# A change to a kernel

A Trainium2 kernel in raw Bass. Each change is traced through the code before it is run; then its result is given, and at the end why.

## The inputs

From the reference program:

~~~python
D_MODEL = 1024
BATCH = 1
SEQ = 512
DEPTH = 1
RET_HEADS = 4
RET_DK = 64
RET_DV = 128
RET_CHUNK = 128
DSA_HEADS = 8
DSA_KV_HEADS = 2
DSA_HD = 64
IDX_HEADS = 8
IDX_HD = 64
TOPK_MAX = 256
Q_BLOCK = 128
N_EXPERTS = 32
TOP_K = 4
D_EXPERT = D_MODEL
SWIGLU_LIMIT = 7.0
SWIGLU_ALPHA = 1.702
MOE_BLOCK = 128
EPS = 1e-6
RET_W = RET_HEADS * RET_DV
DSA_W = DSA_HEADS * DSA_HD
MIX_W = RET_W + DSA_W
IN_SPLITS = (RET_HEADS * RET_DK,
             RET_HEADS * RET_DK,
             RET_W,
             RET_W,
             DSA_HEADS * DSA_HD,
             DSA_KV_HEADS * DSA_HD,
             DSA_KV_HEADS * DSA_HD,
             IDX_HEADS * IDX_HD,
             IDX_HD,
             IDX_HEADS)
IN_COLS = sum(IN_SPLITS)
kernel_name = 'hybrid_retention_dsa_moe_layer'
_drawn_inputs = setup_inputs
def setup_inputs(seed: int = 0) -> dict:
    key = jax.random.key(seed)
    ks = jax.random.split(key, 16)
    f32 = jnp.float32
    def nrm(k, shape, scale):
        return jax.random.normal(k, shape, f32) * scale
    return {
        'x': nrm(ks[0], (BATCH, SEQ, D_MODEL), 1.0),
        'c': nrm(ks[1], (BATCH, D_MODEL), 1.0),
        'ada_w': nrm(ks[2], (DEPTH, D_MODEL, 6 * D_MODEL), 0.5 * D_MODEL ** -0.5),
        'ada_b': nrm(ks[3], (DEPTH, 6 * D_MODEL), 0.02),
        'norm1_g': 1.0 + nrm(ks[4], (DEPTH, D_MODEL), 0.02),
        'w_in': nrm(ks[5], (DEPTH, D_MODEL, IN_COLS), D_MODEL ** -0.5),
        'mix_scale': 1.0 + nrm(ks[6], (DEPTH, MIX_W), 0.02),
        'w_o': nrm(ks[7], (DEPTH, MIX_W, D_MODEL), MIX_W ** -0.5),
        'norm2_g': 1.0 + nrm(ks[8], (DEPTH, D_MODEL), 0.02),
        'router_w': nrm(ks[9], (DEPTH, D_MODEL, N_EXPERTS), D_MODEL ** -0.5),
        'router_b': nrm(ks[10], (DEPTH, N_EXPERTS), 0.01),
        'w_gu': nrm(ks[11], (DEPTH, N_EXPERTS, D_MODEL, 2 * D_EXPERT), D_MODEL ** -0.5),
        'b_gu': nrm(ks[12], (DEPTH, N_EXPERTS, 2 * D_EXPERT), 0.01),
        'w_down': nrm(ks[13], (DEPTH, N_EXPERTS, D_EXPERT, D_MODEL), D_EXPERT ** -0.5),
        'b_down': nrm(ks[14], (DEPTH, N_EXPERTS, D_MODEL), 0.01),
        'final_g': 1.0 + nrm(ks[15], (D_MODEL,), 0.02),
    }
def setup_inputs(seed=0):
    import zlib
    import numpy as np
    out = dict(_drawn_inputs(seed))
    spreads = {}
    factors = {'norm1_g': 3.105,
     'mix_scale': 6.937,
     'norm2_g': 11.527,
     'router_b': 21.462,
     'b_gu': 43.538,
     'b_down': 180.167,
     'final_g': 22.802}
    for name, (base, spread) in spreads.items():
        noise = np.random.default_rng([zlib.crc32(name.encode()), seed]).standard_normal(out[name].shape)
        drawn = base * np.exp(spread * noise) if base else spread * noise
        out[name] = __import__('jax').numpy.asarray(drawn.astype(out[name].dtype))
    for name, factor in factors.items():
        out[name] = (out[name] * factor).astype(out[name].dtype)
    return out
~~~

## The kernel

This version passes the check below. Parts that the changes do not touch are left out, as marked.

~~~python
import math
from contextlib import ExitStack
import numpy as np
import concourse.bass as bass
from concourse import mybir
ALU = mybir.AluOpType
ACT = mybir.ActivationFunctionType
AX = mybir.AxisListType
F32 = mybir.dt.float32
F32R = mybir.dt.float32r
BF16 = mybir.dt.bfloat16
I32 = mybir.dt.int32
U32 = mybir.dt.uint32
P = 128
D = 1024
S = 512
T = S // P
# ... lines 18 to 23 left out
E = 32
K = 4
# ... lines 26 to 28 left out
CAP = P
BLOCKS = S // CAP
OVER = (S * K) // (CAP + 1)
ITEMS = E + OVER
# ... lines 33 to 37 left out
SLOT = 2048
SLOTS = 6
# ... lines 40 to 42 left out
GU, DN = 8, 4
CHUNKS = GU + DN
PARTS = 4
HALF = SLOT // 2
AHEAD = 4
# ... lines 48 to 70 left out
KEY_COLS = HD + IH
def parts_through(h):
# ... lines 73 to 79 stand in the diff
H_DVE = 5
def build(nc, x, c, ada_w, ada_b, norm1_g, w_in, mix_scale, w_o, norm2_g, router_w, router_b,
# ... lines 82 to 85 left out
    w_gu, b_gu, w_down, b_down = w_gu[0], b_gu[0], w_down[0], b_down[0]
    xn2_dram = nc.dram_tensor("xn2_rows", (S, D), F32, kind="Internal").ap()
# ... lines 88 to 93 stand in the diff
        def sb(name, shape, dt=F32):
            return ctx.enter_context(nc.sbuf_tensor(name, shape, dt))
        def sem(name):
            return ctx.enter_context(nc.semaphore(name))
        banks = ctx.enter_context(nc.psum_tensor("bank", [P, 4096], F32))
        bank = [banks[:, 512 * i:512 * i + 512] for i in range(8)]
        ring = sb("ring", [P, SLOTS * SLOT])
        xs = sb("xs", [P, T, D])
# ... lines 102 to 104 left out
        def view(at, *dims):
            n = int(np.prod(dims))
            assert at + n <= AREA, (at, dims)
            v = area[:, at:at + n]
            if len(dims) == 2:
                v = v.rearrange("p (a b) -> p a b", a=dims[0])
            if len(dims) == 3:
                v = v.rearrange("p (a b c) -> p a b c", a=dims[0], b=dims[1])
            return v
# ... lines 114 to 142 left out
        xn2 = view(0, T, D)
        rw = view(4096, KD, E)
        lgt = view(4352, T, E)
        isq = view(11264, 2 * K, P)
        isl = view(12288, 2 * K, P)
# ... lines 148 to 150 left out
        xg = view(16384, D)
        xgT = view(4608, KD, P)
        uc = view(11264, D)
        ys = view(12288, D)
        sg = view(13312, D)
        act = view(17408, D)
        g2_row = view(9216, D)
# ... lines 158 to 164 stand in the diff
        dist = sb("dist", [P, S])
        future = sb("future", [P, S])
        iota_p = dist[:, 0:P]
        after = dist[:, P:2 * P]
        vec_in = view(0, P)[0:72, :]
        eid = sb("eid", [P, 1])
        tok4 = sb("tok4", [P, T * K])
# ... lines 172 to 193 left out
        gates = sb("gates", [P, T, K])
# ... lines 195 to 199 left out
        over_i = sb("over_i", [1, 17], I32)
# ... lines 201 to 206 left out
        e_hi = sb("e_hi", [P, PARTS, SLOT], F32R)
        tail_at = area_at + (nc.sbuf_base - area_at) % 512
        e_lo_at = [nc.sbuf_base, nc.sbuf_base + 4 * SLOT, tail_at, tail_at + 4 * SLOT]
        e_lo = [nc.alloc_sbuf_tensor_at(f"e_lo{n}", [P, SLOT], F32R, offset=at) for n, at in enumerate(e_lo_at)]
# ... lines 211 to 215 left out
        ring_more = sb("ring_more", [P, 2 * SLOT])
# ... lines 217 to 220 left out
            ro = hT[:, 0:4, :].rearrange("p t (h e) -> p t h e", h=RH)
# ... lines 222 to 234 stand in the diff
        dstf, empty = routes[:, 1536:1584], routes[:, 1584:1632]
        dst_i, tok_i = routes[:, 1632:1680].bitcast(I32), routes[:, 1680:1736].bitcast(I32)
# ... lines 237 to 241 left out
        hi_ready, lo_ready, chunk_used = sem("hi_ready"), sem("lo_ready"), sem("chunk_used")
# ... lines 243 to 279 left out
        tables_ready, bias_in, bias_stored = sem("tables_ready"), sem("bias_in"), sem("bias_stored")
# ... lines 281 to 289 stand in the diff
        all_scattered = sem("all_scattered")
        last_rows_in = sem("last_rows_in")
        y_in = [sem(f"y_in{t}") for t in range(T)]
        gates_ready, gates_stored, gate_in = sem("gates_ready"), sem("gates_stored"), sem("gate_in")
        sum_stored, aidx_ready = sem("sum_stored"), sem("aidx_ready")
        last_root, out_ready, out_done = sem("last_root"), sem("out_ready"), sem("out_done")
        def slot(n):
            s = n % SLOTS
            return ring[:, s * SLOT:(s + 1) * SLOT]
# ... lines 299 to 331 left out
            def at(self, c):
                return self.n0 + c
# ... lines 334 to 338 left out
        class Later:
            def __init__(self, i):
                self.i = i
            def at(self, c):
                return self.i * CHUNKS + (c - DN)
            def raw_slot(self, c):
                return c % SLOTS
            def landed(self, c):
                s = c % SLOTS
                return raw_in[s], self.i * 32 + 16 * (c // SLOTS + (1 if s >= 4 else 0))
        def rows_of(t):
            rows = ring[:, t * K * D:(t + 1) * K * D] if t < T - 1 else ring_more[:]
# ... lines 351 to 355 left out
        def _(sp):
            sp.dma_start(cs[:], c.rearrange("o (p k) -> p (o k)", p=P)).then_inc(small_in, 16)
            sp.dma_start(vec_in[0:48, :], ada_b.rearrange("o (j p) -> (o j) p", p=P)).then_inc(small_in, 16)
            sp.dma_start(vec_in[48:56, :], norm1_g.rearrange("o (j p) -> (o j) p", p=P)).then_inc(small_in, 16)
            sp.dma_start(vec_in[56:64, :], norm2_g.rearrange("o (j p) -> (o j) p", p=P)).then_inc(small_in, 16)
            sp.dma_start(vec_in[64:72, :], mix_scale.rearrange("o (j p) -> (o j) p", p=P)).then_inc(small_in, 16)
            for t in range(T):
                sp.dma_start(xs[:, t, :], x[t * P:(t + 1) * P, :]).then_inc(x_in[t], 16)
            def load(n, dst, src):
                sp.dma_start(dst, src).then_inc(landed[n % SLOTS], 16)
# ... lines 366 to 369 left out
            def slot_free(n):
                which = SEQUENCE[n]
                if which == "A":
                    sp.wait_ge(ada_used, LOAD_A.index(n) + 1)
                elif which == "B":
                    sp.wait_ge(rest_used, LOAD_B.index(n) + 1)
                elif which == "W":
                    sp.wait_ge(w_lo_ready, parts_through(2 * LOAD_W.index(n) + 1))
# ... lines 378 to 408 left out
            def gu_chunk(period, c, e):
                s = period.raw_slot(c)
                sp.dma_start(raw(s), w_gu[e, c * P:(c + 1) * P, :]).then_inc(raw_in[s], 16)
            def down_chunk(period, c, q, e):
                s = period.raw_slot(c)
                src = w_down[e, 2 * q * P:(2 * q + 2) * P, :].rearrange("(p k) n -> p k n", k=2)
                sp.dma_start(raw(s).rearrange("p (k n) -> p k n", k=2), src).then_inc(raw_in[s], 16)
            def raw_free(period, c):
                sp.wait_ge(lo_ready, period.at(c) - (SLOTS - 1))
            def up_bias(e):
                for g in range(4):
                    sp.dma_start(bias_g[32 * g:32 * g + 3, :], bias_g_dram[g, e, :, :]).then_inc(g_rows_in, 16)
            def opening(i, e):
                period = Opening(i)
                for c in range(GU):
                    if c == 6:
                        if i == 0:
                            sp.wait_ge(bias_stored, 16)
                        else:
                            sp.wait_ge(chunk_used, period.at(0) - (CHUNKS - 1))
# ... lines 429 to 431 left out
                    elif c == 0:
                        sp.wait_ge(rest_used, 2 * KD)
                    elif 2 <= c < 5:
                        sp.wait_ge(wo_used, c - 1)
                    elif c == 5:
                        sp.wait_ge(dve_full, D_["o31"] + 1)
# ... lines 438 to 448 left out
            def closing(i, e_before):
                period = Later(i)
                for q in range(DN):
                    raw_free(period, q)
                    down_chunk(period, q, q, e_before)
            sp.wait_ge(act_taken, A_RV + 2 * T)
            for g in range(4):
                rows = slice(32 * g, 32 * g + 32)
                sp.dma_start(b_raw[rows, 0:512], b_gu[:, 512 * g:512 * g + 512]).then_inc(bias_in, 16)
            opening(0, 0)
# ... lines 459 to 464 stand in the diff
                e_first = sp.value_load(over_i[0:1, 0:1], min_val=0, max_val=E - 1)
                opening(E, e_first)
                with sp.Fori(E + 1, ITEMS) as i:
                    e = sp.value_load(over_i[0:1, bass.ds(i - E, 1)], min_val=0, max_val=E - 1)
                    e_before = sp.value_load(over_i[0:1, bass.ds(i - (E + 1), 1)], min_val=0, max_val=E - 1)
# ... lines 470 to 475 stand in the diff
            for n in range(2 * T):
                t, cols = n // 2, half_cols(n)
                sp.wait_ge(out_ready, n + 1)
                sp.dma_start(out[t * P:(t + 1) * P, cols], xs[:, t, cols]).then_inc(out_done, 16)
            sp.wait_ge(out_done, 16 * 2 * T)
        @block.gpsimd
        def _(pool):
            steps = [0]
            def done(ins):
                steps[0] += 1
                ins.then_inc(pool_step, 1)
                pool.wait_ge(pool_step, steps[0])
            done(nc.gpsimd.memset(ones[:], 1.0))
            done(nc.gpsimd.memset(epsc[:], EPS))
            done(nc.gpsimd.memset(future[:], 0.0))
# ... lines 491 to 507 left out
            for g in range(4):
                at = (2 * D, 2 * D + 512, 5 * D, 5 * D + 512)[g]
# ... lines 510 to 519 left out
            done(nc.gpsimd.affine_select(out=after, in_=ones[:], compare_op=ALU.is_gt, fill=0.0, base=0,
                                         pattern=[[1, P]], channel_multiplier=-1))
# ... lines 522 to 527 stand in the diff
                pool.dma_start(g_dram[g // 2:g // 2 + 1, (g % 2) * 512:(g % 2) * 512 + 512],
                               g_vals[32 * g:32 * g + 1, :]).then_inc(g_stored, 16)
# ... lines 530 to 537 left out
            for g in range(4):
                pool.dma_start(b_down_cols[32 * g:32 * g + 32, :],
                               b_down[:, 256 * g:256 * g + 256]).then_inc(b_down_in, 16)
            pool.wait_ge(bias_in, 16 * 4)
            done(nc.gpsimd.tensor_scalar(b_raw[64:128, :], b_raw[64:128, :], 1.0, None, ALU.add))
# ... lines 543 to 549 left out
            pool.dma_start(g2_row, g_dram[1].partition_broadcast(P)).then_inc(last_rows_in, 16)
            pool.dma_start(fg_row, final_g.partition_broadcast(P)).then_inc(last_rows_in, 16)
            for t in range(T):
# ... lines 553 to 555 left out
                pool.dma_start(sum_dram[t * P:(t + 1) * P, :], xs[:, t, :]).then_inc(sum_stored, 16)
            pool.wait_ge(xn2_stored, 16 * T)
            last_token, last_row = pool.to_reg(S - 1), pool.to_reg(S * K - 1)
            def gather():
                pool.indirect_dma_start(out=xg, out_offset=None, in_=xn2_dram,
                                        in_offset=bass.IndirectOffsetOnAxis(ap=gidx[:, 0:1], axis=0),
                                        bounds_check=last_token, oob_is_err=False).then_inc(gathered, 16)
            done(nc.gpsimd.memset(tok_i[:, 48:56], 0))
            pool.wait_ge(b_down_in, 64)
            pool.wait_ge(last_rows_in, 32)
            for g in range(4):
                rows = slice(32 * g, 32 * g + 32)
# ... lines 568 to 573 stand in the diff
                gather()
                pool.sem_clear(gidx_ready)
            pool.wait_ge(lists_ready, 1)
            take_rows(slice(1, 2))
            def bring(i, after):
# ... lines 579 to 601 stand in the diff
                if i is 1:
                    bring(1, slice(3, 4))
                    store(1, slice(0, 1))
                    return
                after, before = pool.snap(i + 2), pool.snap(i - 1)
                bring(i, bass.ds(after, 1))
                store(i, bass.ds(before, 1))
            def closing(i):
                store(i, slice(i - 1, i))
                pool.wait_ge(scattered, i * 16)
            opening(0)
            pool.wait_ge(gates_ready, 1)
            pool.dma_start(gate_dram.rearrange("(t p k) o -> p t (k o)", t=T, k=K), gates[:]).then_inc(gates_stored, 16)
            pool.wait_ge(gates_stored, 16)
            pool.wait_ge(sum_stored, 16 * T)
# ... lines 617 to 626 stand in the diff
                    steady(i)
                closing(ITEMS)
            nc.gpsimd.memset(sidx[:], 0).then_inc(all_scattered, 1)
        @block.scalar
        def _(a):
            steps = [0]
            def done(ins):
                steps[0] += 1
                ins.then_inc(act_step, 1)
                a.wait_ge(act_step, steps[0])
            def copy(dst, src, scale=1.0):
                return nc.scalar.activation(dst, src, ACT.Copy, scale=scale)
# ... lines 639 to 646 left out
            copy(nmax[:, 0, 0:1], ident[:, 0:1]).then_inc(y_ready, 1)
            nc.scalar.activation(rt[:, 0:T], ss[:, 0:T], ACT.Sqrt, scale=1.0 / D, bias=epsc[:]).then_inc(rms_root, 1)
            a.wait_ge(rms_inv, 1)
            for t in range(T):
                copy(xn[:, t, :], xs[:, t, :], ri[:, t:t + 1]).then_inc(xn_ready, 1)
            j = A_VEC
            a.wait_ge(act_full, j + 1)
            copy(vecT[:], abank(j)[:, 0:72]).then_inc(act_taken, 1)
            def w_hi_part(h):
# ... lines 656 to 662 left out
                copy(split_half(w_hi, h), w_half(h)).then_inc(w_hi_ready, 1)
            w_hi_part(0)
            a.wait_ge(affine_ready, 1)
            for k in range(KD):
# ... lines 667 to 670 left out
                else:
                    affine(h_whole[k], hbank(k)[:], a1[:, k:k + 1], modA[:, k:k + 1]).then_inc(act_taken, 1)
                    a.wait_ge(act_taken, j + 1)
                    copy(h_hi[:, k, :], h_whole[k]).then_inc(h_hi_ready, 1)
            for h in range(2, AHEAD):
                w_hi_part(h)
            def take(j, dst, scale=1.0, src=None):
                a.wait_ge(act_full, j + 1)
                copy(dst, abank(j)[:] if src is None else src, scale).then_inc(act_taken, 1)
            a.wait_ge(act_full, A_IK + 1)
            copy(ikT[0:HD, :], abank(A_IK)[0:HD, :]).then_inc(key_copied, 1)
            copy(iwT, abank(A_IK)[HD:KEY_COLS, :]).then_inc(act_taken, 1)
# ... lines 683 to 711 left out
            def rows_out_of_bank(half):
                a.wait_ge(rest_used, KD * (half + 1))
                copy(mrow[:, half, :], bank[7][:]).then_inc(mrow_ready, 1)
# ... lines 715 to 769 left out
            def retention_out(k):
                j = A_MIX + k
                a.wait_ge(act_full, j + 1)
                copy(hT[:, k, :], abank(j)[:], vecT[:, 64 + k:65 + k]).then_inc(act_taken, 1)
# ... lines 774 to 785 left out
            def normal(t):
# ... lines 787 to 791 left out
                copy(xn2[:, t, :], xs[:, t, :], ri[:, t:t + 1]).then_inc(xn2_ready, 1)
# ... lines 793 to 802 left out
            def hi(period, c):
                a.wait_ge(*period.landed(c))
                if period.i is not first or c >= PARTS:
                    a.wait_ge(chunk_used, period.at(c) - (PARTS - 1))
                copy(e_hi[:, c % PARTS, :], raw(period.raw_slot(c))).then_inc(hi_ready, 1)
# ... lines 808 to 818 left out
            def x_parts(i):
                for half in range(2):
# ... lines 821 to 827 left out
                    copy(x_hi[:, 4 * half:4 * half + 4, :], xgT[:, 4 * half:4 * half + 4, :]).then_inc(xhi_ready, 1)
# ... lines 829 to 833 left out
            def glu(i, full):
                a.wait_ge(chunk_used, full)
                nc.scalar.activation(sg, banks[:, 0:1024], ACT.Gelu_apprx_sigmoid).then_inc(glu_ready, 1)
# ... lines 837 to 853 left out
            def last_steady():
# ... lines 855 to 862 left out
                for half in range(2):
                    a.wait_ge(at_full, 2 * E + (half - 1))
                    copy(x_hi[:, 4 * half:4 * half + 4, :],
# ... lines 866 to 868 left out
            def closing(i):
                act_parts(i)
# ... lines 871 to 874 left out
            nc.scalar.activation(gates[:], dgate[:], ACT.Exp).then_inc(gate_exp, 1)
            opening(0)
# ... lines 877 to 885 stand in the diff
                    hi(Opening(E), c)
                opening(E)
# ... lines 888 to 898 stand in the diff
        @block.tensor
        def _(pe):
# ... lines 901 to 912 left out
            pe.transpose(abank(A_VEC)[:, 0:72], vec_in, ident[0:72, 0:72]).then_inc(act_full, 1)
# ... lines 914 to 1004 left out
            def by_token(o, h, t):
                pair, rows = slice(h % AHEAD, h % AHEAD + 2), slice(t * P, (t + 1) * P)
# ... lines 1007 to 1200 left out
            def table_turned():
                pe.wait_ge(table_in, 1)
                pe.transpose(bank[5][:, 0:P], tabT, ident[:]).then_inc(table_full, 1)
# ... lines 1204 to 1232 left out
            def gate_up(period):
# ... lines 1234 to 1239 left out
                for b in range(4):
                    rows = slice(32 * b, 32 * b + 3)
                    pe.matmul(bank[b][:], ones_b[rows, :], bias_g[rows, :], start=True, stop=False)
                for c in range(GU):
                    pe.wait_ge(lo_ready, period.at(c) + 1)
# ... lines 1245 to 1250 left out
                    mm.then_inc(chunk_used, 1)
                    if i is 0:
                        beside_first(c)
            def down(period, c0, between=None):
                i = period.i
                pe.wait_ge(y_ready, i)
                pe.wait_ge(alo_ready, i * 2)
                for n in range(DN):
                    c = c0 + n
                    pe.wait_ge(lo_ready, period.at(c) + 1)
                    for k in range(2):
                        kk = 2 * n + k
                        for q in range(2):
                            cols = slice(k * D + q * 512, k * D + q * 512 + 512)
# ... lines 1265 to 1267 left out
                            mm = pe.matmul(bank[4 + q][:], act_lo[:, kk, :], hi, start=False, stop=(kk == KD - 1))
# ... lines 1269 to 1274 stand in the diff
                for c in range(DN):
                    pe.wait_ge(lo_ready, period.at(c) + 1)
                    for k in range(2):
                        kk = 2 * c + k
                        for q in range(2):
                            cols = slice(k * D + q * 512, k * D + q * 512 + 512)
                            hi, lo = e_hi[:, c % PARTS, cols], e_lo[c % PARTS][:, cols]
                            pe.matmul(bank[q][:], x_hi[:, kk, :], hi, start=(kk == 0), stop=False)
# ... lines 1283 to 1288 stand in the diff
                for half in range(2):
# ... lines 1290 to 1294 left out
            def steady(i):
                period = Later(i)
# ... lines 1297 to 1305 left out
            def last_act_turn():
# ... lines 1307 to 1309 left out
                for half in range(2):
                    for q in range(4):
                        mm = pe.transpose(bank[6 + half][:, q * P:(q + 1) * P],
                                          pairs[:, 2 * half + q // 2, q % 2, :], ident[:])
                    mm.then_inc(at_full, 1)
            def last_steady():
                period = Later(E - 1)
# ... lines 1317 to 1321 left out
            def closing(i):
                pe.wait_ge(act_ready, i)
                act_turn(i, 0)
                act_turn(i, 1)
                down(Later(i), 0)
            opening(0)
# ... lines 1328 to 1336 stand in the diff
                    pe.wait_ge(alo_ready, 2 * E + (half - 1))
                    x_turn(E, half)
                pe.wait_ge(y_ready, E + 1)
                opening(E)
# ... lines 1341 to 1369 stand in the diff
            def done(ins):
                steps[0] += 1
                ins.then_inc(dve_step, 1)
                v.wait_ge(dve_step, steps[0])
            tt, ts, stt = nc.vector.tensor_tensor, nc.vector.tensor_scalar, nc.vector.scalar_tensor_tensor
            v.wait_ge(csig_ready, 1)
            tt(sc_c[:], cs[:], csig[:], ALU.mult).then_inc(silu_ready, 1)
            v.wait_ge(rms_root, 1)
            nc.vector.reciprocal(ri[:, 0:T], rt[:, 0:T]).then_inc(rms_inv, 1)
            def w_lo_part(h):
                v.wait_ge(w_hi_ready, parts_through(h))
                tt(split_half(w_lo, h), w_half(h), split_half(w_hi, h).bitcast(F32),
# ... lines 1382 to 1389 left out
            stt(out=a1[:], in0=modA[:, 8:16], scalar=1.0, in1=vecT[:, 48:56], op0=ALU.add,
                op1=ALU.mult).then_inc(affine_ready, 1)
            v.wait_ge(affine_ready, 1)
            w_lo_part(0)
            for k in range(KD):
                if k < H_DVE:
                    v.wait_ge(act_taken, A_HT + k + 1)
                    ts(h_whole[k], hbank(k)[:], a1[:, k:k + 1], modA[:, k:k + 1], ALU.mult,
                       ALU.add).then_inc(h_copied, 1)
# ... lines 1399 to 1401 left out
                tt(h_lo[:, k, :], h_whole[k], h_hi[:, k, :].bitcast(F32), ALU.subtract).then_inc(h_lo_ready, 1)
            for h in range(2, 10):
                w_lo_part(h)
            for n in range(3 * IH):
# ... lines 1406 to 1409 left out
                stt(out=o, in0=rel[:, n % 3, 0:w], scalar=iw[:, t, h:h + 1],
                    in1=future[:, S - w:S] if h == 0 else o, op0=ALU.mult, op1=ALU.add).then_inc(rel_added, 1)
                v.wait_ge(rel_added, n + 1)
            def lo(period, c):
                v.wait_ge(hi_ready, period.at(c) + 1)
                tt(e_lo[c % PARTS][:], raw(period.raw_slot(c)), e_hi[:, c % PARTS, :].bitcast(F32),
                   ALU.subtract).then_inc(lo_ready, 1)
            def x_rest(i):
                for half in range(2):
                    v.wait_ge(xhi_ready, i * 2 + (half + 1))
                    at = slice(4 * half, 4 * half + 4)
                    tt(x_lo[:, at, :], xgT[:, at, :], x_hi[:, at, :].bitcast(F32), ALU.subtract).then_inc(xlo_ready, 1)
# ... lines 1422 to 1445 left out
            for t in range(T):
                v.wait_ge(rgsig_ready, t + 1)
                tt(rgs[:, t, :], dbank(D_RG + t)[:], rsig[:, t, :], ALU.mult).then_inc(dve_taken, 1)
            def gate_rows():
                v.wait_ge(g_bias_in, 64)
                v.wait_ge(mrow_ready, 3)
                for half in range(2):
                    at = slice(64 * half, 64 * half + 64)
                    tt(g_vals[at, :], mrow[at, half, :], g_vals[at, :], ALU.add).then_inc(g_ready, 1)
            v.wait_ge(decay_ready, RH)
            for h in range(RH):
# ... lines 1457 to 1460 left out
                for m in range(T):
                    j = D_RS + h * T + m
                    v.wait_ge(dve_full, j + 1)
                    tt(rs[:, h % 2, RS_AT[m]:RS_AT[m] + RS_W[m]], dbank(j)[:, 0:RS_W[m]],
                       decay[:, h, 0:RS_W[m]], ALU.mult).then_inc(dve_taken, 1)
# ... lines 1466 to 1516 left out
            def choose(t):
                j = D_[f"l{t}"]
                v.wait_ge(dve_full, j + 1)
                tt(lgt[:, t, :], dbank(j)[:, 0:E], rb[:], ALU.add).then_inc(dve_taken, 1)
# ... lines 1521 to 1527 left out
                nc.vector.tensor_reduce(hot32[:, t, :], o.rearrange("p k e -> p e k"), AX.X,
                                        ALU.add).then_inc(hot_ready, 1)
            def place(t):
# ... lines 1531 to 1533 left out
                tt(hotC, hot[:, c4, :], dbank(j)[:, 0:E].unsqueeze(1).broadcast_to((P, K, E)),
                   ALU.mult).then_inc(dve_taken, 1)
# ... lines 1536 to 1554 left out
            def first_places(t):
                done(nc.vector.tensor_copy(first_rank[:, t:t + 1], dbank(D_[f"c{t}"])[:, 0:1]))
                ts(first_slots[:, t, :], iota_p, first_rank[:, t:t + 1], hot32[:, t, 0:1], ALU.is_equal,
                   ALU.mult).then_inc(first_ready, 1)
# ... lines 1559 to 1589 left out
            tt(dgate[:], top8[:, :, 0:K], top8[:, :, 0:1].broadcast_to((P, T, K)), ALU.subtract).then_inc(gate_diff, 1)
# ... lines 1591 to 1610 left out
            done(nc.vector.tensor_reduce(pos[:], tab, AX.X, ALU.max))
            done(ts(flag[:], pos[:], 0.0, None, ALU.is_gt))
# ... lines 1613 to 1616 left out
            ts(sel16[:], iota_p[:, 0:16], pos[:, 0:1], flag[:, 0:1], ALU.is_equal, ALU.mult).then_inc(table_in, 1)
            lo(Opening(0), 7)
            v.wait_ge(gate_exp, 1)
# ... lines 1620 to 1633 stand in the diff
            lists(E, 48).then_inc(tables_ready, 1)
            v.wait_ge(last_rows_in, 32)
            def clip(i, full):
                v.wait_ge(chunk_used, full)
                ts(uc, banks[:, 1024:2048], LIMIT + 1.0, 1.0 - LIMIT, ALU.min, ALU.max).then_inc(up_ready, 1)
            def swiglu(i):
# ... lines 1640 to 1651 stand in the diff
                for c in range(PARTS if i else GU, GU):
                    lo(period, c)
# ... lines 1654 to 1658 left out
            def steady(i):
                period, after = Later(i), Later(i + 1)
# ... lines 1661 to 1663 left out
                for c in range(6, CHUNKS - 1):
# ... lines 1665 to 1672 left out
            def last_steady():
                i = E - 1
                period, after = Later(i), Later(i + 1)
# ... lines 1676 to 1678 left out
                for c in range(6, CHUNKS - 1):
                    lo(period, c)
                clip(i, period.at(GU))
                lo(period, CHUNKS - 1)
# ... lines 1683 to 1685 left out
                for half in range(2):
                    v.wait_ge(ahi_ready, 2 * E + (half - 1))
# ... lines 1688 to 1696 stand in the diff
                v.wait_ge(y_ready, i + 1)
            opening(0)
# ... lines 1699 to 1708 stand in the diff
                opening(E)
# ... lines 1710 to 1715 stand in the diff
                for n in (2 * t, 2 * t + 1):
# ... lines 1717 to 1733 stand in the diff
_OUTS = [((1, S, D), "float32")]
def kernel(**inputs):
# ... lines 1736 to 1739 left out
    for name in _INS:
        a = np.ascontiguousarray(inputs[name])
        arrays[f"in_{name}"] = a
        args.append(nc.dram_tensor(f"in_{name}", a.shape, mybir.dt.from_np(a.dtype), kind="ExternalInput").ap())
    for i, (shape, dtype) in enumerate(_OUTS):
        args.append(nc.dram_tensor(f"out_{i}", shape, mybir.dt.from_np(np.dtype(dtype)),
                                   kind="ExternalOutput").ap())
# ... lines 1747 to 1749 left out
~~~

## The check

Each version is built for the chip and then run in the instruction-level simulator with its race detector on. The run must end, and the outputs must be finite and agree with the reference within bounds. A version can fail by a data race, a semaphore race, a deadlock, NaN or inf, wrong values, a read of memory that it has not written, or a refusal by the build. The simulator fills memory that was never written with NaN and refuses most reads of bytes that still belong to an earlier tile.

## Change 1, to the kernel above

~~~diff
--- before.py
+++ after.py
@@ -73,7 +73,7 @@
     return max(h, 1)
 PAIRS = [(q, 4 + (q ^ 1)) for q in range(4)]
 STEPS = 4 * T
-BIAS_BANKS = [0, 2, 6, 4]
+SUM_BANKS = [2, 4, 6, 0]
 TURN_LAG, VALUE_LAG = 3, 5
 RET_FROM = 5
 SPLIT_EVERY = 3
@@ -88,6 +88,7 @@
     g_dram = nc.dram_tensor("g_rows", (2, D), F32, kind="Internal").ap()
     sum_dram = nc.dram_tensor("sum_rows", (S, D), F32, kind="Internal").ap()
     bias_g_dram = nc.dram_tensor("bias_g_parts", (4, E, 3, 512), BF16, kind="Internal").ap()
+    b_rows_dram = nc.dram_tensor("b_rows_parts", (4, E, 256), F32, kind="Internal").ap()
     gate_dram = nc.dram_tensor("gate_rows", (S * K, 1), F32, kind="Internal").ap()
     ctx = ExitStack()
     with ctx:
@@ -158,7 +159,7 @@
         fg_row = view(10240, D)
         bias_g = view(14336, 256).bitcast(BF16)
         b_down_cols = view(14592, 256)
-        gate_t = view(13312, T, P)
+        one_hot, ys_last = view(17408, T, P), uc
         ones_b = view(15104, P // 2).bitcast(BF16)
         ident = sb("ident", [P, P])
         ones = sb("ones", [P, P])
@@ -222,13 +223,15 @@
         x_hi = sb("x_hi", [P, KD, P], F32R)
         x_lo = sb("x_lo", [P, KD, P], F32R)
         routes = sb("routes", [P, 1736])
-        hot_rows = routes[:, 0:512]
+        gate_t = routes[:, 0:128]
+        b_rows = ring[:, 4 * SLOT:4 * SLOT + D]
+        last_token_of = routes[:, 768:773]
         hot = routes[:, 0:512].rearrange("p (n e) -> p n e", e=E)
         gate_of = routes[:, 640:768].rearrange("p (t e) -> p t e", e=E)
-        gate_4 = routes[:, 0:512].rearrange("p (t g e) -> p t g e", t=T, g=4)
+        gate_rows = routes[:, 640:768]
         hotC = routes[:, 512:640].rearrange("p (n e) -> p n e", e=E)
         hot32 = routes[:, 1024:1152].rearrange("p (t e) -> p t e", e=E)
-        gate = future[:, 65:66]
+        gate, gate_last = future[:, 65:66], future[:, 67:68]
         aidx = future[:, 66:67].bitcast(U32)
         tabT = routes[:, 1280:1408]
         tab = routes[:, 1408:1536]
@@ -281,9 +284,10 @@
         gidx_ready, gathered = sem("gidx_ready"), sem("gathered")
         sidx_ready, scattered = sem("sidx_ready"), sem("scattered")
         g_rows_in = sem("g_rows_in")
-        b_down_in, b_down_ready, gate_4_ready = sem("b_down_in"), sem("b_down_ready"), sem("gate_4_ready")
+        b_rows_stored, b_rows_in = sem("b_rows_stored"), sem("b_rows_in")
+        b_down_in, b_down_ready, gate_of_ready = sem("b_down_in"), sem("b_down_ready"), sem("gate_of_ready")
         rows_left, gate_t_full, gate_t_ready = sem("rows_left"), sem("gate_t_full"), sem("gate_t_ready")
-        bias_half_full, bias_sum_full, bias_added = sem("bias_half_full"), sem("bias_sum_full"), sem("bias_added")
+        sum_full, rows_added = sem("sum_full"), sem("rows_added")
         xt_full, xt_taken, at_full = sem("xt_full"), sem("xt_taken"), sem("at_full")
         ahi_ready, alo_ready = sem("ahi_ready"), sem("alo_ready")
         up_ready, glu_ready, act_ready, y_ready = sem("up_ready"), sem("glu_ready"), sem("act_ready"), sem("y_ready")
@@ -459,6 +463,8 @@
             with sp.Fori(1, E) as i:
                 steady(i, i, i - 1)
             closing(E, E - 1)
+            sp.wait_ge(lo_ready, Later(E).at(0))
+            sp.wait_ge(b_rows_stored, 16)
             sp.wait_ge(tables_ready, 1)
             n_over = sp.value_load(over_i[0:1, 16:17], min_val=0, max_val=OVER)
             with sp.If(n_over > 0):
@@ -470,6 +476,10 @@
                     steady(i, e, e_before)
                 e_last = sp.value_load(over_i[0:1, OVER - 1:OVER], min_val=0, max_val=E - 1)
                 closing(ITEMS, e_last)
+                sp.wait_ge(lo_ready, Later(ITEMS).at(0))
+            for t in range(T):
+                sp.dma_start(b_rows[32 * t:32 * t + 32, :].rearrange("e (g n) -> e g n", g=4),
+                             b_rows_dram.rearrange("g e n -> e g n")).then_inc(b_rows_in, 16)
             sp.wait_ge(all_scattered, 1)
             for t in range(T):
                 sp.dma_start(xs[:, t, :], sum_dram[t * P:(t + 1) * P, :]).then_inc(y_in[t], 16)
@@ -522,6 +532,7 @@
             done(nc.gpsimd.iota(iota_p, pattern=[[1, P]], base=0, channel_multiplier=0,
                                 allow_small_or_imprecise_dtypes=True))
             done(nc.gpsimd.memset(gate, 0.0))
+            done(nc.gpsimd.memset(gate_last, 0.0))
             nc.gpsimd.memset(flag[0:32, :], 0.0).then_inc(late_consts, 1)
             pool.wait_ge(g_ready, 2)
             for g in range(4):
@@ -568,6 +579,7 @@
                 nc.gpsimd.tensor_tensor(b_down_cols[rows, :], b_down_cols[rows, :], g2_row[rows, 256 * g:256 * g + 256],
                                         ALU.mult).then_inc(b_down_ready, 1)
                 pool.wait_ge(b_down_ready, g + 1)
+            pool.dma_start(b_rows_dram.rearrange("g e n -> (g e) n"), b_down_cols).then_inc(b_rows_stored, 16)
             def take_rows(nxt):
                 pool.tensor_copy(gidx[:].bitcast(I32), tok_i[:, nxt]).then_inc(gidx_ready, 1)
                 pool.wait_ge(gidx_ready, 1)
@@ -579,23 +591,30 @@
                 pool.wait_ge(xt_full, i * 2 + 4)
                 pool.wait_ge(gathered, i * 16 + 16)
                 take_rows(after)
-            def store(i, before):
+            def load_gates(before, into):
                 pool.tensor_copy(sidx[:].bitcast(I32), dst_i[:, before]).then_inc(sidx_ready, 1)
                 pool.wait_ge(sidx_ready, 1)
-                pool.indirect_dma_start(out=gate, out_offset=None, in_=gate_dram,
+                pool.indirect_dma_start(out=into, out_offset=None, in_=gate_dram,
                                         in_offset=bass.IndirectOffsetOnAxis(ap=sidx[:, 0:1], axis=0),
                                         bounds_check=last_row, oob_is_err=False).then_inc(gate_in, 16)
                 pool.sem_clear(sidx_ready)
-                pool.wait_ge(y_ready, i + 1)
+            def add_rows(i, before, rows, early=False):
+                if not early:
+                    pool.wait_ge(y_ready, i + 1)
                 if i is not 1:
                     pool.wait_ge(scattered, (i - 1) * 16)
                 pool.tensor_copy(aidx.bitcast(I32), tok_i[:, before]).then_inc(aidx_ready, 1)
+                if early:
+                    pool.wait_ge(y_ready, i + 1)
                 pool.wait_ge(aidx_ready, 1)
                 pool.indirect_dma_start(out=sum_dram,
                                         out_offset=bass.IndirectOffsetOnAxis(ap=aidx[:, 0:1], axis=0),
-                                        in_=ys, in_offset=None, bounds_check=last_token, oob_is_err=False,
+                                        in_=rows, in_offset=None, bounds_check=last_token, oob_is_err=False,
                                         compute_op=ALU.add).then_inc(scattered, 16)
                 pool.sem_clear(aidx_ready)
+            def store(i, before):
+                load_gates(before, gate)
+                add_rows(i, before, ys)
             def opening(i):
                 bring(i, slice(i + 2, i + 3))
             def steady(i):
@@ -617,10 +636,15 @@
             steady(1)
             with pool.Fori(2, E - 1) as i:
                 steady(i)
-            store(E - 1, slice(E - 2, E - 1))
-            closing(E)
             n_over = pool.value_load(over_i[0:1, 16:17], min_val=0, max_val=OVER)
+            load_gates(slice(E - 2, E - 1), gate)
+            pool.wait_ge(gate_in, (E - 1) * 16)
+            load_gates(slice(E - 1, E), gate_last)
+            add_rows(E - 1, slice(E - 2, E - 1), ys, early=True)
+            pool.wait_ge(scattered, (E - 1) * 16)
             with pool.If(n_over > 0):
+                add_rows(E, slice(E - 1, E), ys_last)
+                pool.wait_ge(scattered, E * 16)
                 bring(E - 1, slice(E + 1, E + 2))
                 opening(E)
                 with pool.Fori(E + 1, ITEMS) as i:
@@ -877,9 +901,11 @@
             a.wait_ge(tables_ready, 1)
             with a.Fori(1, E - 1) as i:
                 steady(i)
+            n_over = a.value_load(over_i[0:1, 16:17], min_val=0, max_val=OVER)
             last_steady()
+            a.wait_ge(gate_t_full, 1)
+            copy(gate_t, bank[6][:, 0:P]).then_inc(gate_t_ready, 1)
             first = None
-            n_over = a.value_load(over_i[0:1, 16:17], min_val=0, max_val=OVER)
             with a.If(n_over > 0):
                 x_parts(E)
                 for c in range(PARTS):
@@ -888,11 +914,9 @@
                 with a.Fori(E + 1, ITEMS) as i:
                     steady(i)
                 closing(ITEMS)
-            a.wait_ge(gate_t_full, 1)
-            copy(gate_t, bank[6].rearrange("p (t n) -> p t n", t=T)).then_inc(gate_t_ready, 1)
             nc.scalar.activation(nmax[:, 0, 0:1], epsc[:], ACT.Sqrt)
             for t in range(T):
-                a.wait_ge(bias_added, t + 1)
+                a.wait_ge(rows_added, t + 1)
                 done(nc.scalar.activation(rows_of(t)[:, 1, :], xs[:, t, :], ACT.Square, accum_out=ss[:, t:t + 1]))
                 nc.scalar.activation(rt[:, t:t + 1], ss[:, t:t + 1], ACT.Sqrt, scale=1.0 / D,
                                      bias=epsc[:]).then_inc(last_root, 1)
@@ -1269,6 +1293,9 @@
                     mm.then_inc(chunk_used, 1)
                     if between is not None and n == 2:
                         between()
+            def gate_turn():
+                pe.wait_ge(gate_of_ready, 1)
+                pe.transpose(bank[6][:, 0:P], gate_rows, ident[:]).then_inc(gate_t_full, 1)
             def last_down():
                 period = Later(E)
                 pe.wait_ge(alo_ready, 2 * E)
@@ -1283,6 +1310,8 @@
                             pe.matmul(bank[q][:], x_hi[:, kk, :], lo, start=False, stop=False)
                             mm = pe.matmul(bank[q][:], x_lo[:, kk, :], hi, start=False, stop=(kk == KD - 1))
                     mm.then_inc(chunk_used, 1)
+                    if c == 2:
+                        gate_turn()
             def opening(i):
                 gate_up(Opening(i))
                 pe.wait_ge(gathered, i * 16 + 16)
@@ -1328,9 +1357,9 @@
             pe.wait_ge(tables_ready, 1)
             with pe.Fori(1, E - 1) as i:
                 steady(i)
+            n_over = pe.value_load(over_i[0:1, 16:17], min_val=0, max_val=OVER)
             last_steady()
             last_down()
-            n_over = pe.value_load(over_i[0:1, 16:17], min_val=0, max_val=OVER)
             with pe.If(n_over > 0):
                 pe.wait_ge(gathered, E * 16)
                 for half in range(2):
@@ -1341,29 +1370,29 @@
                 with pe.Fori(E + 1, ITEMS) as i:
                     steady(i)
                 closing(ITEMS)
-            pe.wait_ge(gate_4_ready, 1)
-            for t in range(T):
-                mm = pe.transpose(bank[6][:, t * P:(t + 1) * P], hot_rows[:, t * P:(t + 1) * P], ident[:])
-            mm.then_inc(gate_t_full, 1)
+                pe.wait_ge(y_ready, ITEMS + 1)
             pe.wait_ge(gate_t_ready, 1)
-            pe.wait_ge(b_down_ready, 4)
+            pe.wait_ge(b_rows_in, 64)
+            pe.wait_ge(y_ready, E)
+            def bias_sum(t, half):
+                rows = slice(32 * t, 32 * t + 32)
+                return pe.matmul(bank[SUM_BANKS[t] + half][:], gate_t[rows, :],
+                                 b_rows[rows, half * 512:half * 512 + 512], start=True, stop=False)
+            for half in range(2):
+                for t in range(T - 1):
+                    bias_sum(t, half)
             pe.wait_ge(rows_left, 1)
-            def bias_sums(t, groups):
-                for g in groups:
-                    rows, b = slice(32 * g, 32 * g + 32), BIAS_BANKS[t] + g // 2
-                    mm = pe.matmul(bank[b][:, (g % 2) * 256:(g % 2) * 256 + 256], gate_t[rows, t, :],
-                                   b_down_cols[rows, :], start=True, stop=True)
-                return mm
-            bias_sums(0, (0, 2)).then_inc(bias_half_full, 1)
-            bias_sums(1, (1, 3)).then_inc(bias_half_full, 1)
-            pe.wait_ge(bias_half_full, 2)
-            bias_sums(0, (1, 3)).then_inc(bias_sum_full, 1)
-            bias_sums(1, (0, 2)).then_inc(bias_sum_full, 1)
-            bias_sums(2, (0, 2)).then_inc(bias_half_full, 1)
-            bias_sums(3, (1, 3)).then_inc(bias_half_full, 1)
-            pe.wait_ge(bias_half_full, 4)
-            bias_sums(2, (1, 3)).then_inc(bias_sum_full, 1)
-            bias_sums(3, (0, 2)).then_inc(bias_sum_full, 1)
+            def last_rows(t):
+                for half in range(2):
+                    mm = pe.matmul(bank[SUM_BANKS[t] + half][:], one_hot[:, t, :],
+                                   ys_last[:, half * 512:half * 512 + 512], start=False, stop=True)
+                mm.then_inc(sum_full, 1)
+            last_rows(0)
+            last_rows(1)
+            bias_sum(T - 1, 0)
+            bias_sum(T - 1, 1)
+            last_rows(2)
+            last_rows(3)
         @block.vector
         def _(v):
             steps = [0]
@@ -1620,14 +1649,6 @@
             done(nc.vector.tensor_reduce(ss[:, 0:T], gates[:], AX.X, ALU.add))
             done(nc.vector.reciprocal(ri[:, 0:T], ss[:, 0:T]))
             tt(gates[:], gates[:], ri[:, 0:T].unsqueeze(2).broadcast_to((P, T, K)), ALU.mult).then_inc(gates_ready, 1)
-            v.wait_ge(gates_ready, 1)
-            done(tt(hot, hot, gates.rearrange("p t k -> p (t k)").unsqueeze(2).broadcast_to((P, T * K, E)), ALU.mult))
-            for t in range(T):
-                done(nc.vector.tensor_reduce(gate_of[:, t, :], hot[:, t * K:(t + 1) * K, :].rearrange("p k e -> p e k"),
-                                             AX.X, ALU.add))
-            for t in range(T):
-                o = nc.vector.tensor_copy(gate_4[:, t, :, :], gate_of[:, t, :].unsqueeze(1).broadcast_to((P, 4, E)))
-            o.then_inc(gate_4_ready, 1)
             v.wait_ge(table_full, 3)
             done(nc.vector.tensor_copy(dstf[:, E:48], bank[4][:, 0:16]))
             done(nc.vector.tensor_copy(over_i[:], bank[4][0:1, 32:49]))
@@ -1640,12 +1661,18 @@
                 v.wait_ge(up_ready, i + 1)
                 v.wait_ge(glu_ready, i + 1)
                 stt(out=act, in0=sg, scalar=GLU_TOP, in1=uc, op0=ALU.min, op1=ALU.mult).then_inc(act_ready, 1)
-            def rows_out(i, full, down_banks=banks[:, 2048:3072]):
+            def last_rows_out():
+                v.wait_ge(chunk_used, E * CHUNKS)
+                v.wait_ge(gate_in, E * 16)
+                stt(out=ys_last, in0=banks[:, 0:1024], scalar=gate_last, in1=g2_row, op0=ALU.mult,
+                    op1=ALU.mult).then_inc(y_ready, 1)
+                v.wait_ge(y_ready, E + 1)
+            def rows_out(i, full):
                 v.wait_ge(chunk_used, full)
                 v.wait_ge(gate_in, i * 16)
                 if i is not 1:
                     v.wait_ge(scattered, (i - 1) * 16)
-                stt(out=ys, in0=down_banks, scalar=gate, in1=g2_row, op0=ALU.mult,
+                stt(out=ys, in0=banks[:, 2048:3072], scalar=gate, in1=g2_row, op0=ALU.mult,
                     op1=ALU.mult).then_inc(y_ready, 1)
             def opening(i):
                 period, after = Opening(i), Later(i + 1)
@@ -1688,9 +1715,23 @@
                     at = slice(4 * half, 4 * half + 4)
                     tt(x_lo[:, at, :], bank[6 + half].rearrange("p (k n) -> p k n", k=4),
                        x_hi[:, at, :].bitcast(F32), ALU.subtract).then_inc(alo_ready, 1)
+                rows_out(i, i * CHUNKS + 8)
                 lo(after, 2)
-                rows_out(i, i * CHUNKS + 8)
                 lo(after, 3)
+            def gate_sums():
+                v.wait_ge(gates_ready, 1)
+                done(tt(hot, hot, gates.rearrange("p t k -> p (t k)").unsqueeze(2).broadcast_to((P, T * K, E)),
+                        ALU.mult))
+                for t in range(T):
+                    o = nc.vector.tensor_reduce(gate_of[:, t, :],
+                                                hot[:, t * K:(t + 1) * K, :].rearrange("p k e -> p e k"), AX.X, ALU.add)
+                o.then_inc(gate_of_ready, 1)
+            def last_one_hot():
+                done(nc.vector.tensor_copy(last_token_of[:, 4:5], tok_i[:, E - 1:E]))
+                for t in range(T):
+                    done(ts(last_token_of[:, t:t + 1], last_token_of[:, 4:5], -float(P * t), None, ALU.add))
+                for t in range(T):
+                    ts(one_hot[:, t, :], iota_p, last_token_of[:, t:t + 1], None, ALU.is_equal)
             def closing(i):
                 act_rest(i)
                 rows_out(i, i * CHUNKS)
@@ -1699,10 +1740,13 @@
             steady(1)
             with v.Fori(2, E - 1) as i:
                 steady(i)
+            n_over = v.value_load(over_i[0:1, 16:17], min_val=0, max_val=OVER)
             last_steady()
-            rows_out(E, E * CHUNKS, banks[:, 0:1024])
-            n_over = v.value_load(over_i[0:1, 16:17], min_val=0, max_val=OVER)
+            gate_sums()
+            last_one_hot()
+            last_rows_out()
             with v.If(n_over > 0):
+                v.wait_ge(scattered, E * 16)
                 x_rest(E)
                 for c in range(PARTS):
                     lo(Opening(E), c)
@@ -1710,6 +1754,7 @@
                 with v.Fori(E + 1, ITEMS) as i:
                     steady(i)
                 closing(ITEMS)
+                done(nc.vector.memset(one_hot, 0.0))
             def final(t):
                 v.wait_ge(last_root, t + 1)
                 done(nc.vector.reciprocal(ri[:, t:t + 1], rt[:, t:t + 1]))
@@ -1717,17 +1762,17 @@
                     o = xs[:, t, half_cols(n)]
                     stt(out=o, in0=o, scalar=ri[:, t:t + 1], in1=fg_row[:, half_cols(n)], op0=ALU.mult,
                         op1=ALU.mult).then_inc(out_ready, 1)
-            def add_bias(t):
+            def add_rows_of(t):
                 v.wait_ge(y_in[t], 16)
-                v.wait_ge(bias_sum_full, t + 1)
-                at = 512 * BIAS_BANKS[t]
-                tt(xs[:, t, :], xs[:, t, :], banks[:, at:at + 1024], ALU.add).then_inc(bias_added, 1)
+                v.wait_ge(sum_full, t + 1)
+                at = 512 * SUM_BANKS[t]
+                tt(xs[:, t, :], xs[:, t, :], banks[:, at:at + 1024], ALU.add).then_inc(rows_added, 1)
             nc.vector.memset(flag[:], 0.0).then_inc(rows_left, 1)
-            add_bias(0)
+            add_rows_of(0)
             for t in range(T):
                 if t + 1 < T:
-                    add_bias(t + 1)
-                v.wait_ge(bias_added, t + 1)
+                    add_rows_of(t + 1)
+                v.wait_ge(rows_added, t + 1)
                 final(t)
 _INS = ["x", "c", "ada_w", "ada_b", "norm1_g", "w_in", "mix_scale", "w_o", "norm2_g", "router_w",
         "router_b", "w_gu", "b_gu", "w_down", "b_down", "final_g"]
~~~

### Trace

1. The hunks in order.
 - Constants: `SUM_BANKS = [2, 4, 6, 0]`.
 - DRAM: `b_rows_dram` (4, 32, 256).
 - Views: `one_hot` at area 17408..17920 (over `act`), `ys_last = uc`, `gate_t` at routes 0:128, `b_rows` at ring 8192:9216, `last_token_of` at routes 768:773, `gate_last` at future column 67.
 - Semaphores: `b_rows_stored`, `b_rows_in`, `gate_of_ready`, `sum_full`, `rows_added`.
 - SP: two `lo_ready` waits, four `b_rows` loads.
 - Pool: memset of `gate_last`, store of `b_down_cols`, `store` split in two, new tail.
 - ACT: gate copy and `n_over` load moved earlier.
 - PE: `gate_turn` inside `last_down`, new final sums.
 - DVE: gate sums moved late, `last_one_hot`, `last_rows_out`, `rows_out` ahead of `lo(after, 2)`, `add_rows_of`.

2. Is ring slot 4 free when `b_rows` lands? `Later(32).at(0)` = 384 - 4 = 380. Chunks 380..383 use slots 0..3. Slot 4's last chunk is c = 10 of period 31, index 378, so `lo_ready` >= 380 covers its read. With overflow, the second wait is 47*12 - 4 = 560, the same position. ACT's Square writes `rows_of(2)[:, 1, :]`; with rows of D that is 9216..10240, beside `b_rows`. The rearrangement inside `rows_of` is not printed in full.

3. Data in `b_rows`: `b_down_cols[32g+e]` holds columns 256g of expert e. It is stored as (g e) n and read back as e, g, n into each 32-partition group. `b_down_ready` is waited before the store, and SP waits `b_rows_stored` 16. Four loads give 64, which PE waits for. Shapes and values agree.

4. `hot` is now multiplied late. Formerly routes 0:512 carried `gate_4` from that point to the kernel's end, so that range had no other writer there. The printed removal of `wait_ge(gates_ready, 1)` is matched by the same wait in `gate_sums`. The four reductions run on DVE, whose queue is strict FIFO; the last increments `gate_of_ready`. ACT overwrites routes 0:128 only after PE's transpose, which is after that increment. Transposing `[p, (t e)]` gives row 32t+e, matching `b_rows[32t+e]`.

5. Can `gate_turn` deadlock? PE stops after c = 2 until `gate_sums`. DVE first needs `lo(after, 3)`, so `hi_ready` 384; ACT's hi for it needs `chunk_used` 383 - 3 = 380, already reached before `last_down`. `last_rows_out`, which needs `chunk_used` 384, comes after `gate_sums`. No cycle.

6. The moved `rows_out(31)` waits `chunk_used` 31*12+8 = 380, `gate_in` 496 and `scattered` 480. The 380 chunks have indices below 380; `lo(after, 2)` is index 382. Pool issues gate load 31 right after its loop, without needing `lo` 382. No cycle here either.

7. Pool tail, by number. `store(30)` waits `y_ready` 31, so gate load 31 cannot overwrite `gate` early. The `gate_in` 496 wait orders reuse of `sidx` and keeps the 496 and 512 counts apart. The early `add_rows(31)` waits `scattered` 480 before rewriting `aidx`, then `y_ready` 32 before reading `ys`. `y_ready` starts at 1 from ACT, `rows_out(31)` makes 32, `last_rows_out` 33, and overflow ends at 48.

8. The tail without overflow writes `nc.gpsimd.memset(sidx[:], 0)`, while gate load 32 reads `sidx`. Is that load finished? Pool waits no 512. It does wait `scattered` 496, for a scatter issued after the load from the same Pool. The Trainium skill's DMA page says that SWDGE posts +1 on all 16 engines and that each increment lands only after every earlier write from that engine. Full scatter completion therefore follows the gate load's writes, and its offsets were consumed earlier still. The chip-level order holds; a checker that ignores this rule could object, so some risk stays.

9. `one_hot` lies on `act`. Its last normal reader is PE's `last_act_turn`, raising `at_full` to 64; ACT waits 63/64, and DVE waits `ahi_ready` 63/64 before `last_one_hot`. The ordering is complete. Each `last_token_of` write is closed by `done`. The column subtraction 128t and `iota_p` give the selection [slot, token], the correct stationary orientation. An out-of-range token of 512 or more yields at least 128 after subtracting 384, hence zero rows.

10. `ys_last` replaces `uc` after DVE's own swiglu read. It takes one PSUM input (banks 0 and 1), SBUF `g2_row` and the scalar `gate_last`: legal for VectorE. `gate_last` is zeroed beside `gate`, and `gate_in` 512 precedes the read. Other users of future column 67 could sit in left-out lines; columns 65 and 66 are already treated the same way.

11. PSUM at the end. Early sums for t = 0..2 write banks 2..7. Up banks 2 and 3 were read by `clip` before `y_ready` 32; banks 4 and 5 by `rows_out(31)`; bank 6 is closed by `gate_t_ready`, bank 7 by `alo_ready` 64 in `last_down`. Banks 0 and 1 are written by `bias_sum(3)` after `rows_left`, behind `last_rows_out`. Each bank sees `start=True` once, then accumulation.

12. Do row tiles collide? Each bank gets one 32-row tile, then a full 128-row matmul that shares its row group. `gate_up` does this with `ones_b[rows, :]` followed by full matmuls. The removed `bias_half_full` waits separated two different 32-row tiles in one bank, which no longer occurs.

13. Overflow path: PE's x_turn may reuse bank 6 while ACT copies `gate_t`; the printed lines of that path show no `gate_t_ready` wait, and x_turn's banks are left out. Overflow needs an expert above 128 tokens against an average of 2048/32 = 64, with router bias deviation about 0.21 against logits scaled by a norm factor near 11. That branch is probably not taken. If taken, `one_hot` is zeroed and `uc` is finite, so the sums stay right.

14. `over_i` loads moved earlier: ACT and PE wait `tables_ready` before their loops. Pool follows PE's `xt_full` 6, which comes after that wait.

15. Weighing: no certain fault appears. The riskiest access is the final memset of `sidx`, closed by `pool.wait_ge(scattered, (E - 1) * 16)`; next is bank 6 under overflow, likely not executed. The forecast is a pass.

Verdict before the run: it passes the check (chance of passing: 66 in 100).

### Result

The version deadlocked.

~~~text
DeadlockException: Deadlock detected!
simulate(): machine quiescent with 13 timeline(s) still parked — deadlock:
  Core 0: DVE waits for an instruction of its own.
  The program has branches, so an instruction said to be still to come may never run.
  Core 0: DVE is stuck at I-5844 (TensorScalarPtr, kernel.py:1763): dve_step (Sem140) is 172 and must be >= 173. DVE I-5851 (Reciprocal, kernel.py:1760) would add 1, but comes 5 instructions after this wait, on the same engine; 2 more instructions would add to it.
  Core 0: SP is stuck at I-597 (DMACopy, kernel.py:489): out_ready (Sem231) is 0 and must be >= 1. DVE I-5844 (TensorScalarPtr, kernel.py:1763) would add 1, but DVE is stuck at it; 7 more instructions would add to it.
  Core 0: PL is stuck at I-5884 (EventSemaphore, just after kerne
~~~

## Trying a fix

In DVE's block, `done` adds to the Python list `steps[0]` while the code is traced, but `dve_step` rises only when the instruction runs. The change put `done(nc.vector.memset(one_hot, 0.0))` inside `v.If(n_over > 0)`. With the branch skipped, the memset still counts in `steps[0]`, so every later `done` waits for one too many. The first is the reciprocal of `final(0)`: it brings `dve_step` to 172, while the wait before the next instruction, I-5844 at line 1763, asks 173. The only next increment named is a later Reciprocal at line 1760, behind that wait. SP's `out_ready` 0 follows from this; the message is cut after PL. A repair must keep the traced count equal on both paths while still clearing `one_hot` after overflow. Dropping the wrapper does both. No other printed branch of the change holds a `done`.

~~~diff
--- before.py
+++ after.py
@@ -1755,5 +1755,5 @@
                     steady(i)
                 closing(ITEMS)
-                done(nc.vector.memset(one_hot, 0.0))
+                nc.vector.memset(one_hot, 0.0)
             def final(t):
                 v.wait_ge(last_root, t + 1)
~~~

Without the wrapper, the reciprocal of `final(0)` asks for the 172 that it supplies. Under overflow, the bare memset precedes the memset that raises `rows_left` on the same DVE queue, and PE waits for `rows_left` before reading `one_hot`; the comparisons in `last_one_hot` rely on the same order. The new wait-free memset adds little risk. Wrong values or a late race hidden by the deadlock remain possible, but a pass is likelier. Chance of passing: 85 in 100.

The patched version passed the check.

The pass confirms that the extra count was the fault on the skipped path. The patched version was not run on a chip. The patch cures the fault: `one_hot` is still cleared under overflow, and only the memset's increment of `dve_step` and the wait right after it are given up. The deadlock message fits a skipped branch, so the run does not show the bare memset's order before PE's read; that rests on the DVE queue's order and on `rows_left`.

## Why change 1 failed

The rule comes from the printed body of `done`: the Python count rises once while the program is built, whichever way a runtime branch goes, and the semaphore rises only when the instruction runs. Before the change, the printed lines of DVE's overflow branch held no `done`, so both paths agreed. By the code's own waits, a chip would hang too whenever `n_over` is 0 (not run); with the branch taken, the counts would agree (not run).

The trace in hindsight. Step 13 left out the deciding point. Its expectation that the branch "is probably not taken" fits the message, but it considered only the memset's value ("`one_hot` is zeroed"), never its synchronisation. Step 1 had not listed the memset at all, so no step treated it as an instruction with an increment and a wait.

The assumption was that a skipped branch leaves the rest of the program untouched. Following the skipped path to the first later `done`, in `final`, would have shown a target that cannot be reached.

The conclusions of steps 5 and 6 that there is no cycle hold for the waits they examined. Step 15's ranking put `sidx` and bank 6 first; the message reports neither, and the patched version alters nothing about either. Step 15's "no certain fault" was false for the very path that step 13 thought likely.

To carry over. When a change adds a counted helper such as `done` inside a runtime branch, compare the build-time count with the increments on the skipped path, and check the first later wait on that semaphore.
